# A change to a kernel

A Trainium2 kernel in raw Bass. Each change is traced through the code before it is run; then its result is given, and at the end why.

## The inputs

From the reference program:

~~~python
D_MODEL = 1024
BATCH = 1
SEQ = 512
DEPTH = 1
HEAD_DIM = 64
N_MIXERS = 4
GROUP_WIDTH = D_MODEL // N_MIXERS
N_GROUP_HEADS = GROUP_WIDTH // HEAD_DIM
BLOCK = 128
RMS_EPS = 1e-6
SWA_WINDOW = 128
SWA_KV_HEADS = N_GROUP_HEADS // 2
POOL_WINDOWS = (2, 4, 8, 16)
POOL_GROUP_CH = GROUP_WIDTH // len(POOL_WINDOWS)
CMP_LEN = 32
CMP_STRIDE = 16
SEL_BLOCK = 64
NSA_TOP_N = 16
NSA_WINDOW = 512
NSA_FORCE = 1e4
DN_CONV = 4
DN_CHUNK = 64
N_EXPERT_GROUPS = 4
EXPERTS_PER_GROUP = 4
EXPERT_TOP_K = 2
D_EXPERT = D_MODEL // 2
IN_SIZES = (GROUP_WIDTH, SWA_KV_HEADS * HEAD_DIM, SWA_KV_HEADS * HEAD_DIM,
            GROUP_WIDTH,
            GROUP_WIDTH, 6 * HEAD_DIM, 3 * N_GROUP_HEADS,
            3 * GROUP_WIDTH, GROUP_WIDTH, N_GROUP_HEADS, N_GROUP_HEADS)
IN_WIDTH = sum(IN_SIZES)
IN_OFFSETS = tuple(int(o) for o in np.cumsum(IN_SIZES)[:-1])
kernel_name = 'hybrid_parallel_heads_hier_moe'
F32 = jnp.float32
~~~

The reference program's inputs, by name, type and shape:

~~~text
x: float32 [1, 512, 1024]
c: float32 [1, 1024]
norm_mix: float32 [1, 1024]
norm_ffn: float32 [1, 1024]
final_norm: float32 [1024]
w_ada: float32 [1, 1024, 6144]
b_ada: float32 [1, 6144]
w_in: float32 [1, 1024, 2452]
w_out: float32 [1, 1024, 1024]
attn_sink: float32 [1, 4]
w_pool: float32 [1, 4, 64, 64]
pool_scale: float32 [1, 256]
cmp_pos: float32 [1, 2, 32, 64]
cmp_w1: float32 [1, 2, 2048, 64]
cmp_w2: float32 [1, 2, 64, 64]
conv_w: float32 [1, 4, 768]
a_log: float32 [1, 4]
dt_bias: float32 [1, 4]
dn_norm: float32 [1, 64]
w_route_group: float32 [1, 1024, 4]
b_route_group: float32 [1, 4]
w_route_expert: float32 [1, 1024, 16]
b_route_expert: float32 [1, 16]
w_gate: float32 [1, 4, 4, 1024, 512]
w_up: float32 [1, 4, 4, 1024, 512]
w_down: float32 [1, 4, 4, 512, 1024]
~~~

## The kernel

This version passes the check below. Parts that the changes do not touch are left out, as marked.

~~~python
from contextlib import ExitStack
import concourse.bass as bass
from concourse import mybir
F32 = mybir.dt.float32
BF16 = mybir.dt.bfloat16
I32 = mybir.dt.int32
U32 = mybir.dt.uint32
ALU = mybir.AluOpType
ACT = mybir.ActivationFunctionType
AX = mybir.AxisListType
P = 128
D = 1024
KT = D // P
S = 512
ST = S // P
HD = 64
H = 4
GW = 256
IN_SIZES = dict(aq=256, ak=128, av=128, pool=256, cq=256, ckv=384, cg=12, dqkv=768, dz=256, db=4, da=4)
OFF = {}
_o = 0
for _n, _w in IN_SIZES.items():
    OFF[_n] = _o
    _o += _w
IN_W = _o
CONV = 4
POOLW = (2, 4, 8, 16)
CMP_LEN, CMP_STRIDE = 32, 16
NCMP = (S - CMP_LEN) // CMP_STRIDE + 1
CH = 64
NCH = S // CH
G, EG = 4, 4
E = G * EG
F = 512
FT = F // P
EXTRA = 7
ROWS = (E + EXTRA) * P
EPS = 1e-6
NEG = -1e30
ZBA = 256 + 8
NTOK = ZBA
class Link:
    def __init__(self, eng, done):
        self.eng, self.done, self.n = eng, done, 0
    def __call__(self, ins):
        self.n += 1
        ins.then_inc(self.done, 1)
        self.eng.wait_ge(self.done, self.n)
def sbuf_map(nc):
    base = 16512
    ctx_tensors = {}
    def at(name, off, shape, dt=F32):
        n = 4 if dt in (F32, I32, U32) else 2
        for x in shape[1:]:
            n *= x
        assert base + off + n <= 229368, (name, off, n)
        ctx_tensors[name] = nc.alloc_sbuf_tensor_at(name, shape, dt, offset=base + off)
        spans.append((name, off, n))
        return off + (n + 31) // 32 * 32
    spans = []
    K = 1024
# ... lines 62 to 93 left out
    RX = R1 + 80 * K
# ... lines 95 to 99 left out
    RN = RX + 16 * K
# ... lines 101 to 109 left out
    RH = RN + 16 * K
# ... lines 111 to 179 left out
def build(nc, A, out):
    ctx = ExitStack()
    T = sbuf_map(nc)
# ... lines 183 to 197 left out
    cT, csil = stat("cT", KT), stat("csil", KT)
    mod = stat("mod", 48)
    A1, A2 = stat("A1", KT), stat("A2", KT)
    ss, rstd = stat("ss", ST), stat("rstd", ST)
    ss2, rstd2 = stat("ss2", ST), stat("rstd2", ST)
    sinkb, alogb, dtb = stat("sinkb", H), stat("alogb", H), stat("dtb", H)
# ... lines 204 to 219 left out
    PS = [ctx.enter_context(nc.psum_tensor(f"ps{i}", [P, 512], F32)) for i in range(8)]
    sems = {}
    dve_link, pool_link = [None], [None]
    def sem(name):
        if name not in sems:
            sems[name] = ctx.enter_context(nc.semaphore(name))
        return sems[name]
    W = T["win"]
    CC = (T["cc"], T["cc1"])
    idf, idb, cols = T["idf"], T["idb"], T["cols"]
    def in_cols(name, a=0, n=P):
        return lambda k: W[:, k, OFF[name] + a:OFF[name] + a + n]
    MOVED = {"aq": ((0, 0), (2, 1), (1, 2), (3, 3)), "ckv": ((2, 2), (4, 3), (3, 4), (5, 5))}
# ... lines 233 to 243 left out
    NI = len(items)
    PB = 6
    out_count = []
    seen = {"act": 0, "dve": 0}
    for it in items:
        seen[it[2]] += 1
        out_count.append((it[2], seen[it[2]]))
    ZBA_OUT = 6 + ST - 1
    GSUM = PS[6][:, 64:128]
    def bank_empty(eng, n):
        who, k = out_count[n]
        eng.wait_ge(sem("proj_out_" + who), k)
    def all_out(eng, n):
        for who in ("act", "dve"):
            k = max([c for w, c in out_count[:n + 1] if w == who])
            eng.wait_ge(sem("proj_out_" + who), k)
    def empty_item(eng, scalar, n):
# ... lines 261 to 271 left out
        elif name == "v":
            parts = [(T["va"][:, j, :], bank[:, 0:P]), (T["vsw"][:, j, :], bank[:, P:2 * P]),
                     (T["cg"][:, j, :], bank[:, 2 * P:2 * P + 12])]
        elif name != "ksw":
            dst = T[name][:, j, :]
        if name == "ksw":
            lo, hi = slice(0, HD), slice(HD, P)
            parts = [(T["kselT"][lo, 0, :], bank[lo, :]), (T["kselT"][hi, 0, :], bank[lo, :]),
                     (T["kwinT"][lo, 0, :], bank[hi, :]), (T["kwinT"][hi, 0, :], bank[hi, :])]
        elif name != "v":
            parts = [(dst, src)]
        for n_part, (d, s) in enumerate(parts):
            if scalar:
                ins = nc.scalar.activation(d, s, ACT.Copy, scale=scale)
            elif scale != 1.0:
                ins = nc.vector.tensor_scalar(d, s, scale, None, ALU.mult)
            else:
                ins = nc.vector.tensor_copy(d, s)
        ins.then_inc(signal, 1)
    HP_CHUNKS = 512 // P
    ada_v = A["w_ada"][0].rearrange("(p k) n -> p k n", k=KT)
    win_v = A["w_in"][0].rearrange("(k p) n -> p k n", p=P)
    WIN_GROUPS = [(OFF["dqkv"], OFF["dz"]), (OFF["dz"], IN_W), (OFF["ckv"], OFF["dqkv"]),
                  (OFF["cq"], OFF["ckv"]), (0, OFF["cq"])]
    GROUP_DMAS = (1, 1, 6, 1, 5)
    GROUP_OF = {"cin": 0, "zba": 1, "kcvT": 2, "ksw": 2, "cqT": 3, "aqT": 4, "akT": 4, "plT": 4, "v": 4}
    HPS = 12
    def ada_slot(n):
        if n == 2:
            return T["ada2"][:], sem("ada_in2"), 16
        slot = n if n < 2 else (n + 1) % 2
        return T["ada"][:, slot], sem(f"ada_in{slot}"), 16 * max(1, (n + 1) // 2)
    groups = [("swa", h) for h in range(H)]
    for pair in range(2):
        for kind in ("cmp", "sel", "win"):
            for h in (2 * pair, 2 * pair + 1):
                groups.append((kind, h))
    units = []
    for gi, (kind, h) in enumerate(groups):
        for i in range(ST):
            j0 = max(i - 1, 0) if kind == "swa" else 0
            nk = NCMP if kind == "cmp" else (i + 1 - j0) * P
            units.append((gi, kind, h, i, j0, nk))
    NU = len(units)
    SLOTS = NU // ST
    SCORE, PROB_T, YBANK = PS[5], PS[6], PS[7]
    BANK_DONE = {1: 0, 3: 1, 9: 4, 15: 5}
    def q_of(kind, h, i):
        tok = slice(i * P, (i + 1) * P)
        if kind == "swa":
            pb = HD * (h // 2)
            return T["aqT"][pb:pb + HD, h % 2, tok], pb
        pb = HD * (h % 2)
        return T["cqT"][pb:pb + HD, h // 2, tok], pb
# ... lines 326 to 343 left out
    def act_compress(act):
        act.wait_ge(sem("hid_mm"), 1)
        nc.scalar.activation(T["hid"][:, 0:NCMP], SCORE[:, 0:NCMP], ACT.Silu).then_inc(sem("hid"), 1)
    def dve_compress(dve):
        v = nc.vector
        dve.wait_ge(sem("kc_mm"), 1)
        v.tensor_copy(T["kc"][:, 0:NCMP], SCORE[:, HD:HD + NCMP])
        v.tensor_copy(T["vc"][0:NCMP, :], SCORE[0:NCMP, P:P + HD]).then_inc(sem("kc_out"), 1)
# ... lines 352 to 407 left out
    def dve_attention_start(dve):
        v = nc.vector
        v.tensor_scalar(nsink, sinkb, -1.0, None, ALU.mult).then_inc(sem("cnt"), 1)
        dve.wait_ge(sem("scalars"), 4)
        dve.wait_ge(sem("cnt"), 2)
    def dve_attention_step(dve, s):
        v = nc.vector
        link = dve_link[0]
# ... lines 416 to 448 left out
    def act_attention_step(act, s):
        a = nc.scalar
        if s < NU:
# ... lines 452 to 461 left out
            a.activation(T["pr"][:, s % 2, 0:nk], SCORE[:, 0:nk], ACT.Exp, bias=m,
                         accum_out=den[:, s % 2:s % 2 + 1]).then_inc(sem("exp"), 1)
        if 2 <= s < NU + 2:
            w = s - 2
# ... lines 466 to 477 left out
    def pe_pool_products(pe):
        t = nc.tensor
        pe.wait_ge(sem("pool_d"), 4)
        pe.wait_ge(sem("exp"), NU)
        for c in range(2):
            for b in range(2):
                pb = slice(HD * b, HD * b + HD)
                ins = t.matmul(PS[2 + 2 * c + b][pb, :], T["wpool"][pb, c, :], T["pd"][pb, c, :], start=True, stop=True)
        ins.then_inc(sem("pool_mm"), 1)
    def dve_pool_output(dve):
        v = nc.vector
        dve.wait_ge(sem("pool_mm"), 1)
        for c in range(2):
            for b in range(2):
                pb = slice(HD * b, HD * b + HD)
                v.tensor_scalar(T["yT"][pb, 2 + c, :], PS[2 + 2 * c + b][pb, :], cols[pb, 64 + c:65 + c], None,
                                ALU.mult).then_inc(sem("y_out"), 1)
    def act_dn_norm(act):
        act.wait_ge(sem("var"), 3)
        nc.scalar.activation(rso, sso, ACT.Sqrt).then_inc(sem("sd"), 1)
    def pool_compress(pool):
        g = nc.gpsimd
        all_out(pool, NI - 1)
        x = T["kcvT"][:, 0, :].rearrange("p (n l) -> p n l", l=CMP_STRIDE)
        for b in range(2):
            pos = cols[:, 91 + CMP_STRIDE * b:91 + CMP_STRIDE * (b + 1)]
            ins = g.tensor_tensor(T["kpos"][:, b, :].rearrange("p (n l) -> p n l", l=CMP_STRIDE), x,
                                  pos.unsqueeze(1).broadcast_to([P, S // CMP_STRIDE, CMP_STRIDE]), ALU.add)
        ins.then_inc(sem("kpos"), 1)
    def pool_windows(pool, n):
        g = nc.gpsimd
        link = pool_link[0]
# ... lines 510 to 527 left out
    xn2_d = nc.dram_tensor("xn2_rows", [S, D], F32).ap()
    yo_d = nc.dram_tensor("expert_rows", [ROWS, D], F32).ap()
# ... lines 530 to 532 left out
    NPAIR = E // 2
    def load_gate_up(q, e, b):
        for n, v in enumerate((wg_v, wu_v)):
            q.dma_start(gu[b][:, n], v[e]).then_inc(sem(f"gu_in{b}"), 16)
    def load_down(q, e, b):
        q.dma_start(dn[b][:], wd_v[e]).then_inc(sem(f"dn_in{b}"), 16)
    def sync_moe(sp):
# ... lines 540 to 546 left out
        for i in range(ST):
            if i == 3:
                sp.wait_ge(sem("oproj_mm"), ST)
                load_gate_up(sp, 1, 1)
            sp.wait_ge(sem("xn2"), i + 1)
            sp.dma_start(xn2_d[i * P:(i + 1) * P, :], T["xn2"][:, i % 2, :]).then_inc(sem(f"xn2_st{i % 2}"), 16)
        sp.dma_start(T["fnb"][:], A["final_norm"].partition_broadcast(P)).then_inc(sem("fn_in"), 16)
        with sp.Fori(0, NPAIR - 1) as j:
            for b in range(2):
# ... lines 556 to 565 left out
        for i in range(ST):
            sp.wait_ge(sem("final"), i + 1)
            sp.dma_start(out[0, i * P:(i + 1) * P, :], T["x2"][:, i, :]).then_inc(sem("out_st"), 16)
        sp.wait_ge(sem("out_st"), 16 * ST)
    def pe_rows(pe, n, b, came):
        pe.wait_ge(sem(f"xg_in{b}"), came)
        pe.wait_ge(sem("xgT_a"), n)
        pe.wait_ge(sem("xgT_d"), n)
        for k in range(KT):
            ins = nc.tensor.transpose(PS[6 + k // 4][:, (k % 4) * P:(k % 4 + 1) * P],
                                      T["xg"][:, b, k * P:(k + 1) * P], idf[:])
        ins.then_inc(sem("xg_tr"), 1)
    def pe_gate_up(pe, n, b, came):
        pe.wait_ge(sem(f"gu_in{b}"), came)
        pe.wait_ge(sem("xgT_a"), n + 1)
        pe.wait_ge(sem("xgT_d"), n + 1)
        for k in range(KT):
            for w in range(2):
                ins = nc.tensor.matmul(PS[2 * b + w][:, :], T["xgT"][:, k, :], gu[b][:, w, k, :], start=(k == 0),
                                       stop=(k == KT - 1))
        ins.then_inc(sem("gu_mm"), 1)
    def pe_hidden(pe, n, b):
        pe.wait_ge(sem("hidm"), n + 1)
        for f in range(FT):
            ins = nc.tensor.transpose(PS[2 * b][:, f * P:(f + 1) * P], T["hidm"][:, f * P:(f + 1) * P], idf[:])
        ins.then_inc(sem("hid_tr"), 1)
    def pe_down(pe, n, b, came, first=False):
        pe.wait_ge(sem("hidT"), n + 1)
        pe.wait_ge(sem(f"dn_in{b}"), came)
        if not first:
            pe.wait_ge(sem("yo_d"), n)
        for f in range(FT):
            for w in range(2):
                ins = nc.tensor.matmul(PS[4 + w][:, :], T["hidT"][:, f, :], dn[b][:, f, w * 512:(w + 1) * 512],
                                       start=(f == 0), stop=(f == FT - 1))
        ins.then_inc(sem("dn_mm"), 1)
    def act_rows(act, n):
        act.wait_ge(sem("xg_tr"), n + 1)
        for k in range(4):
            ins = nc.scalar.activation(T["xgT"][:, k, :], PS[6][:, k * P:(k + 1) * P], ACT.Identity,
                                       scale=A2[:, k:k + 1], bias=mod[:, 24 + k:25 + k])
        ins.then_inc(sem("xgT_a"), 1)
    def act_silu(act, n, b):
        act.wait_ge(sem("gu_mm"), n + 1)
        nc.scalar.activation(T["sg"][:], PS[2 * b][:, :], ACT.Silu).then_inc(sem("sg"), 1)
    def act_hidden(act, n, b):
        act.wait_ge(sem("hid_tr"), n + 1)
        nc.scalar.activation(T["hidT"][:].rearrange("p a b -> p (a b)"), PS[2 * b][:, :],
                             ACT.Copy).then_inc(sem("hidT"), 1)
    def act_output(act, n):
        act.wait_ge(sem("yo_d"), n + 1)
        act.dma_start(yo_d.rearrange("(t p) d -> t p d", p=P)[n], T["yo"][:]).then_inc(sem("yo_st"), 16)
    def dve_rows(dve, n):
        dve.wait_ge(sem("xg_tr"), n + 1)
        for k in range(4, KT):
            ins = nc.vector.tensor_scalar(T["xgT"][:, k, :], PS[7][:, (k - 4) * P:(k - 3) * P], A2[:, k:k + 1],
                                          mod[:, 24 + k:25 + k], ALU.mult, ALU.add)
        ins.then_inc(sem("xgT_d"), 1)
    def dve_product(dve, n, b):
        dve.wait_ge(sem("sg"), n + 1)
        nc.vector.tensor_tensor(T["hidm"][:], T["sg"][:], PS[2 * b + 1][:, :], ALU.mult).then_inc(sem("hidm"), 1)
    def dve_output(dve, n, first=False):
        dve.wait_ge(sem("dn_mm"), n + 1)
        if not first:
            dve.wait_ge(sem("yo_st"), n * 16)
        for w in range(2):
            c = slice(w * 512, (w + 1) * 512)
            ins = nc.vector.tensor_tensor(T["yo"][:, c], PS[4 + w][:, :], T["g2b"][:, c], ALU.mult)
        ins.then_inc(sem("yo_d"), 1)
    def extras(eng, body):
        eng.wait_ge(sem("route_i"), 1)
        n_extra = eng.value_load(T["route_i"][0:1, 0:1], min_val=0, max_val=EXTRA)
        for x in range(EXTRA):
            with eng.If(n_extra > x):
                body(x, E + x)
    Y_ORDER = (0, 1, 4, 5, 2, 3, 6, 7)
    def output_products(i, ks):
        for k in ks:
            for n in range(2):
                ins = nc.tensor.matmul(PS[2 * (i % 2) + n][:, :], T["yT"][:, k, i * P:(i + 1) * P],
                                       T["wout"][:, k, n * 512:(n + 1) * 512], start=(k == Y_ORDER[0]),
                                       stop=(k == Y_ORDER[-1]))
        return ins
    def pe_output_start(pe):
        pe.wait_ge(sem("wout_in"), 16)
        pe.wait_ge(sem("wT_out"), ST)
        pe.wait_ge(sem("o_out"), ST)
        pe.wait_ge(sem("y_att"), 4)
        output_products(0, Y_ORDER[:4])
        pe.wait_ge(sem("y_out"), 4)
        output_products(0, Y_ORDER[4:KT - 2])
    def pe_moe(pe):
        t = nc.tensor
        pe.wait_ge(sem("wr_in"), 64)
        pe.wait_ge(sem("y_out"), 6)
        pe.wait_ge(sem("y_att"), 4)
        for k in range(KT):
            t.matmul(PS[7][:, 80:100], mod[:, 24 + k:25 + k].broadcast_to([P, P]), T["wr"][:, k, :], start=(k == 0),
                     stop=(k == KT - 1))
        for i in range(ST + 1):
            if i < ST:
                if i >= 2:
                    pe.wait_ge(sem("x2"), i - 1)
                output_products(i, Y_ORDER if i else Y_ORDER[KT - 2:]).then_inc(sem("oproj_mm"), 1)
            if i >= 1:
                w = i - 1
                pe.wait_ge(sem("xn2"), w + 1)
                if w:
                    pe.wait_ge(sem("x2T"), 2 * w)
                for k in range(KT):
                    ins = t.transpose(PS[4 + k // 4][:, (k % 4) * P:(k % 4 + 1) * P],
                                      T["xn2"][:, w % 2, k * P:(k + 1) * P], idf[:])
                ins.then_inc(sem("x2_tr"), 1)
                pe.wait_ge(sem("x2T"), 2 * w + 2)
                pe.wait_ge(sem("wrA"), 1)
                lg = PS[7][:, w * 20:w * 20 + 20]
                for k in range(KT):
                    ins = t.matmul(lg, T["x2T"][:, k, :], T["wrA"][:, k, :], start=(k == 0), stop=(k == KT - 1))
                ins.then_inc(sem("logit_mm"), 1)
        pe.wait_ge(sem("chosen"), 1)
        ch = T["chosen"]
        rank = PS[6][:, 0:(ST + 1) * E]
        t.matmul(rank, T["before"][:], ch[:].rearrange("p i e -> p (i e)"), start=True, stop=False)
        for i in range(1, ST + 1):
# ... lines 690 to 714 left out
        def extra(x, n):
            pe_rows(pe, n, 0, 16 * (NPAIR + x + 1))
            pe_gate_up(pe, n, 0, 32 * (NPAIR + x + 1))
            pe_hidden(pe, n, 0)
            pe_down(pe, n, 0, 16 * (NPAIR + x + 1))
        extras(pe, extra)
    def pe_rows_first(pe):
        pe.wait_ge(sem("xg_in0"), 16)
        for k in range(KT):
            ins = nc.tensor.transpose(PS[6 + k // 4][:, (k % 4) * P:(k % 4 + 1) * P], T["xg"][:, 0, k * P:(k + 1) * P],
                                      idf[:])
        ins.then_inc(sem("xg_tr"), 1)
    def act_moe(act):
        a = nc.scalar
        for i in range(ST):
            act.wait_ge(sem("x2"), i + 1)
            if i:
                act.wait_ge(sem("ss"), ST + i)
            a.activation(T["sqs"][:], T["x2"][:, i, :], ACT.Square, accum_out=ss2[:, i:i + 1]).then_inc(sem("ss"), 1)
            act.wait_ge(sem("var"), 3 + i + 1)
            a.activation(rstd2[:, i:i + 1], ss2[:, i:i + 1], ACT.Sqrt).then_inc(sem("sd"), 1)
            act.wait_ge(sem("x2_tr"), i + 1)
            if i:
                act.wait_ge(sem("logit_mm"), i)
            for n in range(2):
                a.activation(T["x2T"][:, 4 * n:4 * n + 4, :].rearrange("p a b -> p (a b)"), PS[4 + n][:, :],
                             ACT.Copy).then_inc(sem("x2T"), 1)
        act.wait_ge(sem("exp_in"), 1)
        a.activation(T["eg"][:], T["eg"][:], ACT.Exp).then_inc(sem("exp_out"), 1)
        act.wait_ge(sem("exp_in"), 2)
        a.activation(T["ed"][:], T["ed"][:], ACT.Exp).then_inc(sem("exp_out"), 1)
        load_down(act, 1, 1)
        act_rows(act, 0)
        act_silu(act, 0, 0)
        act_rows(act, 1)
        with act.Fori(0, NPAIR - 1) as j:
            for n, b in ((j * 2 + 1, 1), (j * 2 + 2, 0)):
                act_hidden(act, n - 1, 1 - b)
                act_silu(act, n, b)
                act_rows(act, n + 1)
# ... lines 755 to 762 left out
        def extra(x, n):
            act_rows(act, n)
            act_silu(act, n, 0)
            act_hidden(act, n, 0)
            act_output(act, n)
        extras(act, extra)
        for i in range(ST):
            act.wait_ge(sem("x3"), i + 1)
            if i:
                act.wait_ge(sem("ss"), 2 * ST + i)
            a.activation(T["sqs"][:], T["x2"][:, i, :], ACT.Square, accum_out=ss[:, i:i + 1]).then_inc(sem("ss"), 1)
            act.wait_ge(sem("var"), 3 + ST + i + 1)
            a.activation(rstd[:, i:i + 1], ss[:, i:i + 1], ACT.Sqrt).then_inc(sem("sd"), 1)
    def dve_moe(dve):
        v = nc.vector
        link = dve_link[0]
        dve.wait_ge(sem("wr_in"), 64)
        v.tensor_tensor(T["wrA"][:], T["wr"][:], A2.unsqueeze(2).broadcast_to([P, KT, 20]),
                        ALU.mult).then_inc(sem("wrA"), 1)
        dve.wait_ge(sem("gb"), 4)
        for i in range(ST):
            dve.wait_ge(sem("oproj_mm"), i + 1)
            dve.wait_ge(sem("xr_in"), 16)
            for n in range(2):
                link(v.tensor_tensor(T["x2"][:, i, n * 512:(n + 1) * 512], PS[2 * (i % 2) + n][:, :],
                                     T["g1b"][:, n * 512:(n + 1) * 512], ALU.mult))
            v.tensor_tensor(T["x2"][:, i, :], T["x2"][:, i, :], T["xr"][:, i], ALU.add).then_inc(sem("x2"), 1)
            c = slice(i, i + 1)
            dve.wait_ge(sem("ss"), ST + i + 1)
            v.tensor_scalar(ss2[:, c], ss2[:, c], 1.0 / D, EPS, ALU.mult, ALU.add).then_inc(sem("var"), 1)
            dve.wait_ge(sem("sd"), 3 + i + 1)
            link(v.reciprocal(rstd2[:, c], rstd2[:, c]))
            if i >= 2:
                dve.wait_ge(sem("x2_tr"), i - 1)
                dve.wait_ge(sem(f"xn2_st{i % 2}"), 16)
            v.tensor_scalar(T["xn2"][:, i % 2, :], T["x2"][:, i, :], rstd2[:, c], None, ALU.mult).then_inc(sem("xn2"), 1)
        dve.wait_ge(sem("logit_mm"), ST)
        lg = T["lg"]
        link(v.memset(T["chosen"][:, ST, :], 0.0))
        link(v.tensor_tensor(T["rb"][:], T["rb"][:], PS[7][:, 80:100], ALU.add))
        link(v.tensor_tensor(lg[:], PS[7][:, 0:ST * 20].rearrange("p (i e) -> p i e", i=ST),
                             T["rb"][:].unsqueeze(1).broadcast_to([P, ST, 20]), ALU.add))
        rg, mx, t4, mn, jm = lg[:, :, 0:G], T["mx"][:], T["t4"][:], T["mn"][:], T["jm"][:]
        def wide(x, n=4):
            return x.unsqueeze(2).broadcast_to([P, ST, n])
        def top(src, first):
            link(v.tensor_reduce(mx, src, AX.X, ALU.max))
            link(v.tensor_tensor(t4, src, wide(mx), ALU.is_equal))
            link(v.tensor_tensor(t4, t4, jm.unsqueeze(1).broadcast_to([P, ST, 4]), ALU.mult))
            link(v.tensor_reduce(mn, t4, AX.X, ALU.min))
            link(v.tensor_tensor(first, jm.unsqueeze(1).broadcast_to([P, ST, 4]), wide(mn), ALU.is_equal))
        ohg, oh1, oh2, le, m1 = (T[n][:] for n in ("ohg", "oh1", "oh2", "le", "m1"))
        top(rg, ohg)
        v.tensor_tensor(T["eg"][:], rg, wide(mx), ALU.subtract).then_inc(sem("exp_in"), 1)
        e16 = T["e16"]
        e4 = e16[:].rearrange("p i (g e) -> p i g e", g=G)
        link(v.tensor_tensor(e4, lg[:, :, G:20].rearrange("p i (g e) -> p i g e", g=G),
                             ohg.unsqueeze(3).broadcast_to([P, ST, G, EG]), ALU.mult))
        link(v.tensor_reduce(le, e16[:].rearrange("p i (g e) -> p i e g", g=G), AX.X, ALU.add))
        top(le, oh1)
# ... lines 823 to 893 left out
        def extra(x, n):
            dve_rows(dve, n)
            dve_product(dve, n, 0)
            dve_output(dve, n)
# ... lines 898 to 900 left out
        for i in range(ST + 1):
# ... lines 902 to 910 left out
            c, x = slice(i, i + 1), T["x2"][:, i, :]
            dve.wait_ge(sem("ss"), 2 * ST + i + 1)
            v.tensor_scalar(ss[:, c], ss[:, c], 1.0 / D, EPS, ALU.mult, ALU.add).then_inc(sem("var"), 1)
            dve.wait_ge(sem("sd"), 3 + ST + i + 1)
            link(v.reciprocal(rstd[:, c], rstd[:, c]))
            v.scalar_tensor_tensor(x, x, rstd[:, c], T["fnb"][:], ALU.mult, ALU.mult).then_inc(sem("final"), 1)
# ... lines 917 to 922 left out
        def gather(n):
            g.indirect_dma_start(T["xg"][:, n % 2 if n < E else 0, :], None, xn2_d,
                                 at(ap=T["list"][:, n:n + 1], axis=0)).then_inc(
                sem(f"xg_in{n % 2 if n < E else 0}"), 16)
# ... lines 927 to 930 left out
        def extra(x, n):
            pool.wait_ge(sem("xg_tr"), n)
            gather(n)
            pool.wait_ge(sem("yo_st"), 16 * (n + 1))
# ... lines 935 to 941 left out
    def _(sp):
        def load_ada(n):
            if n >= 3:
                sp.wait_ge(sem("ada_used"), {3: 1, 4: 2}.get(n, n - 1))
            to, signal, _ = ada_slot(n)
            sp.dma_start(to, ada_v[:, :, n * 512:(n + 1) * 512]).then_inc(signal, 16)
        sp.dma_start(cT, A["c"][0].rearrange("(p k) -> p k", k=KT)).then_inc(sem("c_in"), 16)
        sp.dma_start(T["x"][:], A["x"][0].rearrange("(i p) d -> p i d", p=P)).then_inc(sem("x_in"), 16)
        for n in range(4):
            load_ada(n)
        for g, (a, b) in enumerate(WIN_GROUPS):
            moved = {0: "aq", OFF["ckv"]: "ckv"}.get(a)
            if moved:
                for f, to in MOVED[moved]:
                    f, to = a + HD * f, a + HD * to
                    sp.dma_start(W[:, :, to:to + HD], win_v[:, :, f:f + HD]).then_inc(sem(f"win_in{g}"), 16)
                if moved == "ckv":
                    sp.dma_start(W[:, :, a:a + P], win_v[:, :, a:a + P]).then_inc(sem(f"win_in{g}"), 16)
                a += IN_SIZES[moved]
            sp.dma_start(W[:, :, a:b], win_v[:, :, a:b]).then_inc(sem(f"win_in{g}"), 16)
        sp.wait_ge(sem("xT"), KT)
        for name, o in (("g1b", 2 * D), ("g2b", 5 * D)):
            sp.dma_start(T[name][:], A["b_ada"][0, o:o + D].partition_broadcast(P)).then_inc(sem("gb_in"), 16)
        for n in range(4, HPS):
            load_ada(n)
        sp.wait_ge(sem("proj_mm"), NI)
        w1v = A["cmp_w1"][0].rearrange("b (l d) e -> b d l e", d=HD)
        sp.dma_start(T["w1"][0:HD], w1v[0]).then_inc(sem("w1_in"), 16)
        sp.dma_start(T["w1"][HD:P], w1v[1]).then_inc(sem("w1_in"), 16)
        sp.dma_start(T["w2"][0:HD], A["cmp_w2"][0, 0]).then_inc(sem("w1_in"), 16)
        sp.dma_start(T["w2"][HD:P], A["cmp_w2"][0, 1]).then_inc(sem("w1_in"), 16)
        sp.wait_ge(sem("kc_out"), 1)
        sp.dma_start(T["wout"][:], A["w_out"][0].rearrange("(k p) n -> p k n", p=P)).then_inc(sem("wout_in"), 16)
        sync_moe(sp)
    @block.gpsimd
    def _(pool):
        link = pool_link[0] = Link(pool, sem("pool_step"))
        g = nc.gpsimd
        def select(t, pattern, base, cm, fill, op=ALU.is_ge):
            link(g.affine_select(out=t, in_=t, pattern=pattern, compare_op=op, fill=fill, base=base,
                                 channel_multiplier=cm))
        for t in (idf[:], idb[:]):
            link(g.memset(t, 0.0))
            select(t, [[-1, P]], 0, 1, 1.0, ALU.not_equal)
# ... lines 986 to 1027 left out
            g.tensor_scalar(T["hT"][:, k, :], T["hT"][:, k, :], A1[:, k:k + 1], mod[:, k:k + 1],
                            ALU.mult, ALU.add).then_inc(sem("hT_pool"), 1)
        link(g.memset(T["zero"][:], 0.0))
        for x in range(EXTRA):
            r = (E + x) * P
            g.dma_start(yo_d[r:r + P, :].rearrange("p (a b) -> p a b", b=P),
                        T["zero"][:].unsqueeze(1).broadcast_to([P, D // P, P])).then_inc(sem("yo_zero"), 16)
        pool.wait_ge(sem("dtok_out"), 6)
        for n in range(2):
# ... lines 1037 to 1040 left out
        def sl_decays(i):
            if i >= 1:
                pool.wait_ge(sem("dec_mm"), i)
            g.tensor_tensor(T["asl"][:], T["sl"][:].unsqueeze(1).broadcast_to([P, H, P]),
                            ga[:, i, :].unsqueeze(2).broadcast_to([P, H, P]), ALU.mult).then_inc(sem("asl"), 1)
        for i in range(ST):
            def scaled(dst, src, col):
                o = T[dst][:, i, :].rearrange("p (h d) -> p h d", h=H)
                x = T["dtok"][:, i, src * GW:(src + 1) * GW].rearrange("p (h d) -> p h d", h=H)
                return g.tensor_tensor(o, x, col.unsqueeze(2).broadcast_to([P, H, HD]), ALU.mult)
# ... lines 1051 to 1059 left out
            for lv in range(1, 6):
                pool.wait_ge(sem("low"), i + 1)
                if lv >= 3:
                    pool.wait_ge(sem("y_mm"), 5 * i + lv - 2)
                elif i >= 1:
                    pool.wait_ge(sem("y_mm"), 5 * i)
                g.tensor_tensor(CC[lv % 2][:], T["low"][:], T["lev"][:, lv].unsqueeze(1).broadcast_to([P, H, P]),
                                ALU.mult).then_inc(sem("cc"), 1)
            pool_windows(pool, i)
        pool_moe(pool)
    @block.scalar
    def _(act):
        link = Link(act, sem("act_step"))
        a = nc.scalar
        rows = T["small"]
        q = sem("small_in")
        act.dma_start(T["small"][0:48, :], A["b_ada"][0].rearrange("(r c) -> r c", c=P)).then_inc(q, 16)
        act.dma_start(T["small"][48:56, :], A["norm_mix"][0].rearrange("(r c) -> r c", c=P)).then_inc(q, 16)
        act.dma_start(T["small"][56:64, :], A["norm_ffn"][0].rearrange("(r c) -> r c", c=P)).then_inc(q, 16)
        act.dma_start(T["small"][64:66, :], A["pool_scale"][0].rearrange("(r c) -> r c", c=P)).then_inc(q, 16)
        act.dma_start(T["small"][66:90, :], A["conv_w"][0].rearrange("j (r c) -> (j r) c", c=P)).then_inc(q, 16)
        for b in range(2):
            act.dma_start(T["small"][90:91, HD * b:HD * b + HD], A["dn_norm"]).then_inc(q, 16)
            act.dma_start(T["small"][91:123, HD * b:HD * b + HD], A["cmp_pos"][0, b]).then_inc(q, 16)
        for n, (t, name) in enumerate(((sinkb, "attn_sink"), (alogb, "a_log"), (dtb, "dt_bias"))):
            act.dma_start(t, A[name][0].partition_broadcast(P)).then_inc(sem("bc_in"), 16)
        for b in range(2):
            act.dma_start(T["wpool"][HD * b:HD * b + HD],
                          A["w_pool"][0].rearrange("(c b) i o -> b i c o", b=2)[b]).then_inc(sem("bc_in"), 16)
        act.dma_start(T["wr"][:, :, 0:G], A["w_route_group"][0].rearrange("(k p) e -> p k e", p=P)).then_inc(sem("wr_in"), 16)
        act.dma_start(T["wr"][:, :, G:20], A["w_route_expert"][0].rearrange("(k p) e -> p k e", p=P)).then_inc(sem("wr_in"), 16)
        act.dma_start(T["rb"][:, 0:G], A["b_route_group"][0].partition_broadcast(P)).then_inc(sem("wr_in"), 16)
        act.dma_start(T["rb"][:, G:20], A["b_route_expert"][0].partition_broadcast(P)).then_inc(sem("wr_in"), 16)
        act.wait_ge(sem("c_in"), 16)
        a.activation(csil, cT, ACT.Silu).then_inc(sem("csil"), 1)
        for i in range(ST):
            act.wait_ge(sem("x_in"), 16)
            if i:
                act.wait_ge(sem("ss"), i)
            a.activation(T["hT"][:, 0:2, :].rearrange("p a b -> p (a b)"), T["x"][:, i, :], ACT.Square,
                         accum_out=ss[:, i:i + 1]).then_inc(sem("ss"), 1)
        act.wait_ge(sem("var"), 1)
        a.activation(rstd, ss, ACT.Sqrt).then_inc(sem("sd"), 1)
        for k in range(KT):
            act.wait_ge(sem("xT"), k + 1)
            a.activation(T["hT"][:, k, :], PS[k % 4][:, :], ACT.Copy).then_inc(sem("xT_out"), 1)
        def silu_conv(c):
            act.wait_ge(sem("conv_done"), c + 1)
            a.activation(T["cout"][:, c % 2, :], T["cout"][:, c % 2, :], ACT.Silu).then_inc(sem("conv_silu"), 1)
        for n in range(NI):
            if items[n][2] == "act":
                act.wait_ge(sem("proj_mm"), n + 1)
                empty_item(act, True, n)
            if 2 <= n < 8:
                silu_conv(n - 2)
            if n == ZBA_OUT:
                all_out(act, ZBA_OUT)
                act.wait_ge(sem("bc_in"), 80)
                zb = T["zba"]
                a.activation(beta, zb[:, :, GW:GW + H], ACT.Sigmoid).then_inc(sem("scalars"), 1)
                a.activation(zb[:, :, 0:GW], zb[:, :, 0:GW], ACT.Silu).then_inc(sem("scalars"), 1)
                a.activation(negA, alogb, ACT.Exp).then_inc(sem("scalars"), 1)
            if n == ZBA_OUT + 1:
                act.wait_ge(sem("sp_abs"), 1)
# ... lines 1124 to 1126 left out
            if n == ZBA_OUT + 4:
                act.wait_ge(sem("sq_sum"), 2)
                act.wait_ge(sem("var"), 2)
                a.activation(rqk, sqk, ACT.Sqrt).then_inc(sem("sd"), 1)
                act.wait_ge(sem("g_mm"), 1)
                a.activation(egc.rearrange("p a b -> p (a b)"), GSUM[:, 0:16], ACT.Exp)
# ... lines 1133 to 1172 left out
    GB = {4: ("g1b", 0), 5: ("g1b", 1), 10: ("g2b", 0), 11: ("g2b", 1)}
    @block.vector
    def _(dve):
        v = nc.vector
        link = dve_link[0] = Link(dve, sem("dve_step"))
        def ada_sum(n):
            o = T[f"acc{n % 2}"][:]
            piece, signal, came = ada_slot(n)
            dve.wait_ge(signal, came)
            if n >= 2:
                dve.wait_ge(sem("ada_mm"), n - 1)
            link(v.tensor_scalar(o, piece[:, 0, :], csil[:, 0:1], None, ALU.mult))
            for k in range(1, KT):
                ins = v.scalar_tensor_tensor(o, piece[:, k, :], csil[:, k:k + 1], o, ALU.mult, ALU.add)
                if k < KT - 1:
                    link(ins)
            ins.then_inc(sem("ada_used"), 1)
        dve.wait_ge(sem("csil"), 1)
        ada_sum(0)
        dve.wait_ge(sem("ss"), ST)
        v.tensor_scalar(ss, ss, 1.0 / D, EPS, ALU.mult, ALU.add).then_inc(sem("var"), 1)
        dve.wait_ge(sem("sd"), 1)
        link(v.reciprocal(rstd, rstd))
        for i in range(ST):
# ... lines 1197 to 1209 left out
            v.tensor_scalar(T["hT"][:, k, :], T["hT"][:, k, :], A1[:, k:k + 1], mod[:, k:k + 1],
                            ALU.mult, ALU.add).then_inc(sem("hT_dve"), 1)
        for b in range(2):
            dve.wait_ge(sem("xT"), KT)
            v.memset(T["cin"][:, b, 0:CONV], 0.0).then_inc(sem("cin_pad"), 1)
        dve.wait_ge(sem("masks"), 2)
        v.reciprocal(poolrec, poolrec).then_inc(sem("cnt"), 1)
# ... lines 1217 to 1229 left out
        def log_decays_in():
            all_out(dve, ZBA_OUT)
            dve.wait_ge(sem("bc_in"), 80)
            za = T["zba"][:, :, GW + H:GW + 2 * H]
            link(v.tensor_tensor(sp1, za, dtb.unsqueeze(1).broadcast_to([P, ST, H]), ALU.add))
            v.scalar_tensor_tensor(sp2, sp1, -1.0, sp1, ALU.mult, ALU.min).then_inc(sem("sp_abs"), 1)
        def log_decays():
            dve.wait_ge(sem("sp_ln"), 1)
            link(v.scalar_tensor_tensor(sp1, sp1, 0.0, sp2, ALU.max, ALU.add))
            dve.wait_ge(sem("scalars"), 3)
            v.scalar_tensor_tensor(ga, sp1, -1.0, negA.unsqueeze(1).broadcast_to([P, ST, H]), ALU.mult,
                                   ALU.mult).then_inc(sem("ga"), 1)
        def square_sums():
            dve.wait_ge(sem("qk_sq"), 2)
            for n in range(2):
                v.tensor_reduce(sqk[:, :, 4 * n:4 * n + 4], T["sq"][:, n].rearrange("p i (h d) -> p i h d", h=H),
                                AX.X, ALU.add).then_inc(sem("sq_sum"), 1)
            dve.wait_ge(sem("sq_sum"), 2)
            v.tensor_scalar(sqk, sqk, 1e-6, None, ALU.add).then_inc(sem("var"), 1)
        rq, rk = rqk[:, :, 0:4], rqk[:, :, 4:8]
        def token_scales():
            dve.wait_ge(sem("sd"), 2)
            link(v.reciprocal(rqk, rqk))
            link(v.tensor_scalar(rq, rq, 0.125, None, ALU.mult))
            dve.wait_ge(sem("g_exp"), 1)
            dve.wait_ge(sem("scalars"), 1)
            link(v.tensor_tensor(rqe, rq, egc, ALU.mult))
            link(v.tensor_tensor(rkd, rk, kdec, ALU.mult))
            link(v.tensor_tensor(rkbe, rk, egc, ALU.mult))
            v.tensor_tensor(rkbe, rkbe, beta, ALU.mult).then_inc(sem("d_scales"), 1)
# ... lines 1260 to 1296 left out
        def flat(t):
            return t[:].rearrange("p a b -> p (a b)")
        def output_squares(i):
            dve.wait_ge(sem("o_out"), i + 1)
            o = T["osb"][:, i, :]
            link(v.tensor_tensor(T["qd"][:, i, :], o, o, ALU.mult))
            link(v.tensor_reduce(sso[:, i, :], T["qd"][:, i, :].rearrange("p (h d) -> p h d", h=H), AX.X, ALU.add))
            link(v.tensor_tensor(o, o, T["zba"][:, i, 0:GW], ALU.mult))
        for i in range(ST):
# ... lines 1306 to 1320 left out
            link(v.scalar_tensor_tensor(tt[:], low[:], -1.0, T["lev"][:, 0].unsqueeze(1).broadcast_to([P, H, P]),
                                        ALU.mult, ALU.mult))
            v.tensor_tensor(tt[:], tt[:], idf[:].unsqueeze(1).broadcast_to([P, H, P]), ALU.add).then_inc(sem("tt"), 1)
            dve.wait_ge(sem("kk_mm"), 2 * i + 2)
            v.tensor_tensor(flat(T["dec"]), PS[3][:, :], flat(T["dec"]), ALU.mult).then_inc(sem("intra"), 1)
# ... lines 1326 to 1359 left out
        output_squares(ST - 1)
        v.tensor_scalar(sso, sso, 1.0 / HD, EPS, ALU.mult, ALU.add).then_inc(sem("var"), 1)
        dve_pool_output(dve)
        dve.wait_ge(sem("sd"), 3)
        link(v.reciprocal(rso, rso))
        for i in range(ST):
            o = T["osb"][:, i, :].rearrange("p (h d) -> p h d", h=H)
            v.tensor_tensor(o, o, rso[:, i, :].unsqueeze(2).broadcast_to([P, H, HD]), ALU.mult).then_inc(sem("o_tok"), 1)
        for c in range(2):
            dve.wait_ge(sem("o_tr"), c + 1)
# ... lines 1370 to 1372 left out
    def _(pe):
        t = nc.tensor
        pe.wait_ge(sem("ident"), 2)
        for k in range(KT):
# ... lines 1377 to 1379 left out
            for i in range(ST):
                ins = t.transpose(PS[k % 4][:, i * P:(i + 1) * P], T["xn"][:, i, k * P:(k + 1) * P], idf[:])
            ins.then_inc(sem("xT"), 1)
        pe.wait_ge(sem("small_in"), 16 * 9)
        t.transpose(PS[7][:, 0:123], T["small"][0:123, :], idf[0:123, 0:123]).then_inc(sem("small_tr"), 1)
        def ada(hp):
            pe.wait_ge(sem("ada_used"), hp + 1)
            acc = T[f"acc{hp % 2}"][:]
            if hp in GB:
                if hp > 4:
                    pe.wait_ge(sem("gb"), {5: 1, 10: 2, 11: 3}[hp])
                ins = t.matmul(PS[7][:, :], T["ones"][:], acc, start=True, stop=True)
            else:
                for c in range(HP_CHUNKS):
                    ins = t.matmul(PS[6][:, 4 * hp + c:4 * hp + c + 1], acc[:, c * P:(c + 1) * P],
                                   T["ones"][:, 0:1], start=True, stop=True)
            ins.then_inc(sem("ada_mm"), 1)
        for hp in range(4):
            ada(hp)
        for n, (name, j, _) in enumerate(items):
            pe.wait_ge(sem(f"win_in{GROUP_OF[name]}"), 16 * GROUP_DMAS[GROUP_OF[name]])
            if n == 0:
                pe.wait_ge(sem("hT_dve"), KT // 2)
                pe.wait_ge(sem("hT_pool"), KT // 2)
            if n >= PB:
                bank_empty(pe, n - PB)
            bank = PS[n % PB]
            if name in ("zba", "v"):
                tok = slice(j * P, (j + 1) * P)
                if name == "zba":
                    cuts = [(bank[:, 0:ZBA], lambda k: W[:, k, OFF["dz"]:OFF["dz"] + ZBA])]
                else:
                    cuts = [(bank[:, 0:P], in_cols("av")), (bank[:, P:2 * P], in_cols("ckv", 4 * HD)),
                            (bank[:, 2 * P:2 * P + 12], in_cols("cg", 0, 12))]
                for o, w in cuts:
                    for k in range(KT):
                        ins = t.matmul(o, T["hT"][:, k, tok], w(k), start=(k == 0), stop=(k == KT - 1))
            else:
                w = {"cin": in_cols("dqkv", P * j), "kcvT": in_cols("ckv"), "ksw": in_cols("ckv", 2 * HD),
                     "cqT": in_cols("cq", P * j), "aqT": in_cols("aq", P * j), "akT": in_cols("ak"),
                     "plT": in_cols("pool", P * j)}[name]
                for k in range(KT):
                    ins = t.matmul(bank[:, :], w(k), T["hT"][:, k, :], start=(k == 0), stop=(k == KT - 1))
# ... lines 1423 to 1556 left out
_NAMES = ["x", "c", "norm_mix", "norm_ffn", "final_norm", "w_ada", "b_ada", "w_in", "w_out", "attn_sink", "w_pool",
          "pool_scale", "cmp_pos", "cmp_w1", "cmp_w2", "conv_w", "a_log", "dt_bias", "dn_norm", "w_route_group",
          "b_route_group", "w_route_expert", "b_route_expert", "w_gate", "w_up", "w_down"]
def kernel(**inputs):
# ... lines 1561 to 1565 left out
    for name in _NAMES:
        a = np.ascontiguousarray(inputs[name])
        arrays["in_" + name] = a
        views[name] = nc.dram_tensor("in_" + name, a.shape, mybir.dt.from_np(a.dtype), kind="ExternalInput").ap()
    out = nc.dram_tensor("out_y", (1, S, D), F32, kind="ExternalOutput").ap()
# ... lines 1571 to 1574 left out
~~~

## The check

Each version is built for the chip and then run in the instruction-level simulator with its race detector on. The run must end, and the outputs must be finite and agree with the reference within bounds. A version can fail by a data race, a semaphore race, a deadlock, NaN or inf, wrong values, a read of memory that it has not written, or a refusal by the build. The simulator fills memory that was never written with NaN and refuses most reads of bytes that still belong to an earlier tile.

## Change 1, to the kernel above

~~~diff
--- before.py
+++ after.py
@@ -291,10 +291,10 @@
     HP_CHUNKS = 512 // P
     ada_v = A["w_ada"][0].rearrange("(p k) n -> p k n", k=KT)
     win_v = A["w_in"][0].rearrange("(k p) n -> p k n", p=P)
-    WIN_GROUPS = [(OFF["dqkv"], OFF["dz"]), (OFF["dz"], IN_W), (OFF["ckv"], OFF["dqkv"]),
+    WIN_GROUPS = [(OFF["dqkv"], OFF["dqkv"] + 2 * P), (OFF["dqkv"] + 2 * P, OFF["dz"]), (OFF["dz"], IN_W), (OFF["ckv"], OFF["dqkv"]),
                   (OFF["cq"], OFF["ckv"]), (0, OFF["cq"])]
-    GROUP_DMAS = (1, 1, 6, 1, 5)
-    GROUP_OF = {"cin": 0, "zba": 1, "kcvT": 2, "ksw": 2, "cqT": 3, "aqT": 4, "akT": 4, "plT": 4, "v": 4}
+    GROUP_DMAS = (1, 1, 1, 6, 1, 5)
+    GROUP_OF = {"cin": 1, "zba": 2, "kcvT": 3, "ksw": 3, "cqT": 4, "aqT": 5, "akT": 5, "plT": 5, "v": 5}
     HPS = 12
     def ada_slot(n):
         if n == 2:
@@ -669,12 +669,12 @@
                 output_products(i, Y_ORDER if i else Y_ORDER[KT - 2:]).then_inc(sem("oproj_mm"), 1)
             if i >= 1:
                 w = i - 1
-                pe.wait_ge(sem("xn2"), w + 1)
+                pe.wait_ge(sem("x2"), w + 1)
                 if w:
                     pe.wait_ge(sem("x2T"), 2 * w)
                 for k in range(KT):
                     ins = t.transpose(PS[4 + k // 4][:, (k % 4) * P:(k % 4 + 1) * P],
-                                      T["xn2"][:, w % 2, k * P:(k + 1) * P], idf[:])
+                                      T["x2"][:, w, k * P:(k + 1) * P], idf[:])
                 ins.then_inc(sem("x2_tr"), 1)
                 pe.wait_ge(sem("x2T"), 2 * w + 2)
                 pe.wait_ge(sem("wrA"), 1)
@@ -731,14 +731,14 @@
             if i:
                 act.wait_ge(sem("ss"), ST + i)
             a.activation(T["sqs"][:], T["x2"][:, i, :], ACT.Square, accum_out=ss2[:, i:i + 1]).then_inc(sem("ss"), 1)
-            act.wait_ge(sem("var"), 3 + i + 1)
-            a.activation(rstd2[:, i:i + 1], ss2[:, i:i + 1], ACT.Sqrt).then_inc(sem("sd"), 1)
             act.wait_ge(sem("x2_tr"), i + 1)
             if i:
                 act.wait_ge(sem("logit_mm"), i)
             for n in range(2):
                 a.activation(T["x2T"][:, 4 * n:4 * n + 4, :].rearrange("p a b -> p (a b)"), PS[4 + n][:, :],
                              ACT.Copy).then_inc(sem("x2T"), 1)
+            act.wait_ge(sem("var"), 3 + i + 1)
+            a.activation(rstd2[:, i:i + 1], ss2[:, i:i + 1], ACT.Sqrt).then_inc(sem("sd"), 1)
         act.wait_ge(sem("exp_in"), 1)
         a.activation(T["eg"][:], T["eg"][:], ACT.Exp).then_inc(sem("exp_out"), 1)
         act.wait_ge(sem("exp_in"), 2)
@@ -793,15 +793,16 @@
             dve.wait_ge(sem("sd"), 3 + i + 1)
             link(v.reciprocal(rstd2[:, c], rstd2[:, c]))
             if i >= 2:
-                dve.wait_ge(sem("x2_tr"), i - 1)
                 dve.wait_ge(sem(f"xn2_st{i % 2}"), 16)
             v.tensor_scalar(T["xn2"][:, i % 2, :], T["x2"][:, i, :], rstd2[:, c], None, ALU.mult).then_inc(sem("xn2"), 1)
         dve.wait_ge(sem("logit_mm"), ST)
         lg = T["lg"]
         link(v.memset(T["chosen"][:, ST, :], 0.0))
         link(v.tensor_tensor(T["rb"][:], T["rb"][:], PS[7][:, 80:100], ALU.add))
-        link(v.tensor_tensor(lg[:], PS[7][:, 0:ST * 20].rearrange("p (i e) -> p i e", i=ST),
-                             T["rb"][:].unsqueeze(1).broadcast_to([P, ST, 20]), ALU.add))
+        for i in range(ST):
+            ins = v.scalar_tensor_tensor(lg[:, i, :], PS[7][:, i * 20:(i + 1) * 20], rstd2[:, i:i + 1], T["rb"][:],
+                                         ALU.mult, ALU.add)
+        link(ins)
         rg, mx, t4, mn, jm = lg[:, :, 0:G], T["mx"][:], T["t4"][:], T["mn"][:], T["jm"][:]
         def wide(x, n=4):
             return x.unsqueeze(2).broadcast_to([P, ST, n])
@@ -1071,7 +1072,8 @@
     def _(act):
         link = Link(act, sem("act_step"))
         a = nc.scalar
-        rows = T["small"]
+        act.wait_ge(sem("c_in"), 16)
+        a.activation(csil, cT, ACT.Silu).then_inc(sem("csil"), 1)
         q = sem("small_in")
         act.dma_start(T["small"][0:48, :], A["b_ada"][0].rearrange("(r c) -> r c", c=P)).then_inc(q, 16)
         act.dma_start(T["small"][48:56, :], A["norm_mix"][0].rearrange("(r c) -> r c", c=P)).then_inc(q, 16)
@@ -1081,17 +1083,6 @@
         for b in range(2):
             act.dma_start(T["small"][90:91, HD * b:HD * b + HD], A["dn_norm"]).then_inc(q, 16)
             act.dma_start(T["small"][91:123, HD * b:HD * b + HD], A["cmp_pos"][0, b]).then_inc(q, 16)
-        for n, (t, name) in enumerate(((sinkb, "attn_sink"), (alogb, "a_log"), (dtb, "dt_bias"))):
-            act.dma_start(t, A[name][0].partition_broadcast(P)).then_inc(sem("bc_in"), 16)
-        for b in range(2):
-            act.dma_start(T["wpool"][HD * b:HD * b + HD],
-                          A["w_pool"][0].rearrange("(c b) i o -> b i c o", b=2)[b]).then_inc(sem("bc_in"), 16)
-        act.dma_start(T["wr"][:, :, 0:G], A["w_route_group"][0].rearrange("(k p) e -> p k e", p=P)).then_inc(sem("wr_in"), 16)
-        act.dma_start(T["wr"][:, :, G:20], A["w_route_expert"][0].rearrange("(k p) e -> p k e", p=P)).then_inc(sem("wr_in"), 16)
-        act.dma_start(T["rb"][:, 0:G], A["b_route_group"][0].partition_broadcast(P)).then_inc(sem("wr_in"), 16)
-        act.dma_start(T["rb"][:, G:20], A["b_route_expert"][0].partition_broadcast(P)).then_inc(sem("wr_in"), 16)
-        act.wait_ge(sem("c_in"), 16)
-        a.activation(csil, cT, ACT.Silu).then_inc(sem("csil"), 1)
         for i in range(ST):
             act.wait_ge(sem("x_in"), 16)
             if i:
@@ -1103,6 +1094,15 @@
         for k in range(KT):
             act.wait_ge(sem("xT"), k + 1)
             a.activation(T["hT"][:, k, :], PS[k % 4][:, :], ACT.Copy).then_inc(sem("xT_out"), 1)
+        for n, (t, name) in enumerate(((sinkb, "attn_sink"), (alogb, "a_log"), (dtb, "dt_bias"))):
+            act.dma_start(t, A[name][0].partition_broadcast(P)).then_inc(sem("bc_in"), 16)
+        for b in range(2):
+            act.dma_start(T["wpool"][HD * b:HD * b + HD],
+                          A["w_pool"][0].rearrange("(c b) i o -> b i c o", b=2)[b]).then_inc(sem("bc_in"), 16)
+        act.dma_start(T["wr"][:, :, 0:G], A["w_route_group"][0].rearrange("(k p) e -> p k e", p=P)).then_inc(sem("wr_in"), 16)
+        act.dma_start(T["wr"][:, :, G:20], A["w_route_expert"][0].rearrange("(k p) e -> p k e", p=P)).then_inc(sem("wr_in"), 16)
+        act.dma_start(T["rb"][:, 0:G], A["b_route_group"][0].partition_broadcast(P)).then_inc(sem("wr_in"), 16)
+        act.dma_start(T["rb"][:, G:20], A["b_route_expert"][0].partition_broadcast(P)).then_inc(sem("wr_in"), 16)
         def silu_conv(c):
             act.wait_ge(sem("conv_done"), c + 1)
             a.activation(T["cout"][:, c % 2, :], T["cout"][:, c % 2, :], ACT.Silu).then_inc(sem("conv_silu"), 1)
@@ -1397,7 +1397,8 @@
         for hp in range(4):
             ada(hp)
         for n, (name, j, _) in enumerate(items):
-            pe.wait_ge(sem(f"win_in{GROUP_OF[name]}"), 16 * GROUP_DMAS[GROUP_OF[name]])
+            group = GROUP_OF[name] if n >= 2 else 0
+            pe.wait_ge(sem(f"win_in{group}"), 16 * GROUP_DMAS[group])
             if n == 0:
                 pe.wait_ge(sem("hT_dve"), KT // 2)
                 pe.wait_ge(sem("hT_pool"), KT // 2)
~~~

### Trace

1. The diff in order.
   - `WIN_GROUPS`: the first column group splits in two, and `GROUP_DMAS` and `GROUP_OF` shift by one. Semaphores `win_in0` to `win_in5`.
   - `pe_moe`: the wait goes from `xn2` to `x2`. The transposes read `T["x2"][:, w]` into PS[4], PS[5].
   - `act_moe`: the `var` wait and the Sqrt into `rstd2` move behind the two `x2T` copies.
   - `dve_moe`: the `x2_tr` wait goes away. `lg` is formed by four `scalar_tensor_tensor` with `rstd2`.
   - scalar block: the `csil` activation moves up, `rows` goes, and nine DMAs (`bc_in`, `wr_in`) move behind the `xT` copies.
   - PE projection: `group` is 0 for n < 2.

2. Column groups. Offsets: aq 0, ak 256, av 384, pool 512, cq 768, ckv 1024, cg 1408, dqkv 1420, dz 2188, db 2444, da 2448, IN_W 2452. The groups are now 1420–1676, 1676–2188, 2188–2452, 1024–1420, 768–1024, 0–768. Only a = 1024 and a = 0 match the `moved` dictionary, now g = 3 and g = 5. For g = 3: four moved pieces, `W[:, :, a:a + P]`, then 1408–1420, six DMAs. For g = 5: four pieces plus 256–768, five. This matches `(1, 1, 1, 6, 1, 5)`. The full multiple of 16 is awaited on each, which the Trainium skill's DMA page requires before data counts as landed.

3. Do items 0 and 1 read only columns 1420–1676? The list `items` is left out. `silu_conv(n - 2)` for n = 2..7 and `ZBA_OUT = 6 + ST - 1` place six cin items first, then four zba. With j = 0 and 1, `in_cols("dqkv", P * j)` reads 1420–1548 and 1548–1676: inside group 0. Item 2 reads 1676–1804 behind `win_in1` >= 16, and item 5 ends at 2188. zba reads 2188–2452 behind `win_in2`. `v` reads `ckv` and `cg` under group 5, where PE has waited on group 3 only if a ksw or kcvT item came earlier. Group order is unchanged in the items list, so that relation is the same as the old 4 versus 2. The printed order hints support j = 0, 1, but the list itself is not shown.

4. Router arithmetic. The old value was (x2 · rstd2) times wrA plus `rb`, where `rb` takes in PS[7][:, 80:100]. The new value is rstd2 · (x2 times wrA) + rb. Token i sits on the partition axis of both `PS[7][:, i * 20:(i + 1) * 20]` and `rstd2[:, i:i + 1]`, so the per-partition scalar belongs to the right token. The shift term stays unscaled, as it must. Only fp32 rounding moves.

5. PE side. At w = 0: `x2` >= 1 follows the add that finishes `T["x2"][:, 0]`. Could PS[4] and PS[5] still be in use, now that the later `xn2` wait is gone? PE's pool products wrote them after `exp` >= NU; their DVE reads carry `y_out`, and `pe.wait_ge(sem("y_out"), 6)` stands before the loop. At w = 1: `x2T` >= 2 says ACT has emptied both banks. At w = 3: `x2T` >= 6. The `x2T` buffer itself is rewritten only after `logit_mm` >= i. No in-between writer of `T["x2"]` exists in the printed lines: DVE's later tiles use other i, and the updates after routing follow `logit_mm` >= ST.

6. Can the new order in ACT close a cycle? Trip i = 0: `x2` 1, Square gives `ss` 5, ACT waits `x2_tr` 1. PE does `output_products(1)` with no x2 wait, then waits `x2` 1 (met), transposes, raises `x2_tr`. ACT copies, `x2T` 2. DVE meanwhile has `ss` 5 and raises `var` to 4; ACT takes Sqrt, `sd` 4; DVE goes on. Trip i = 2: DVE raised `x2` to 3; PE needs `x2` >= 2 for `output_products(3)`, then 3. ACT's `logit_mm` 2 needs `x2T` 4, given in trip 1. Trip 3: PE's last round has no product and needs only `x2` 4 and `x2T` 6. DVE never waits on anything behind `sd` 3+i+1, so every wait has an earlier source.

7. Removed `x2_tr` wait: PE no longer reads `xn2`. Slot 0 is reused at i = 2 behind `xn2_st0` >= 16, slot 1 at i = 3 behind `xn2_st1` >= 16. SP stores tiles 0 and 1 before its i == 3 wait for `oproj_mm`, so both counts come. Tiles 2 and 3 push these semaphores to 32 only after DVE has written those slots, so a value of 16 is unambiguous.

8. New DVE instructions. One PSUM tensor input, one SBUF tensor, a [P, 1] scalar, fp32 SBUF output, all from partition 0: legal, and no cross-quadrant pair. `rb` is final behind its `link`; `rstd2` behind `link(v.reciprocal(...))`. The four outputs are disjoint. Does `link(ins)` on the fourth cover the first three? The Trainium skill describes VectorE as a strict FIFO with the pipeline emptied after each op, so the fourth completing implies the others. PS[7] is idle: `logit_mm` >= ST.

9. Moved DMAs. `bc_in` totals 5 × 16 = 80 and `wr_in` 4 × 16 = 64, still the awaited counts. ACT issues them before its own `bc_in` wait at `ZBA_OUT`. Before that, ACT waits `xT` 1..8, which PE raises from `xn`, `ident` and `xT_out`. `small_in` is issued earlier, so `small_tr` does not depend on the moved block. `wpool` is read by PE after `exp` >= NU, and ACT passed `bc_in` 80 earlier. `wr` and `rb` are read behind `wr_in` 64. Can a late write land on bytes in other use? These buffers formerly had to keep their data from the start, so any other writer in the interval would have spoilt them. Reads of `sinkb` in `dve_attention_start` come after DVE's `bc_in` wait if `log_decays_in` runs first; the call sites are left out.

10. Early `csil`: `c_in` 16 comes from SP's first DMA, which waits for nothing on ACT. `small` is merely issued later, and PE waits 9 × 16 = 144 on 5 + 4 = 9 DMAs. Whether `rows` is used in lines 1124–1126 or 1133–1172 is not shown; every printed use writes `T["small"]`.

11. Parts left out that could matter: `items`, the address map, `pool_moe`, DVE lines 1197–1209. None of the printed lines leads to a failure. The riskiest new access is PE's transposition of `T["x2"][:, w]` ahead of the normalisation, closed by `pe.wait_ge(sem("x2"), w + 1)`; next is the early read of W for items 0 and 1, closed by `win_in0` if these are cin 0 and 1. The forecast is a pass.

Verdict before the run: it passes the check (chance of passing: 86 in 100).

### Result

The version passed the check.

## Why change 1 passed

A near version failed with a semaphore race:

~~~text
SemaphoreRace: PE (I-3424) waits for semaphore $106 win_in0 >= 16, which can be met by SP (I-203) (incremented it to 16) and also by SP (I-205) (incremented it to 48): on hardware the wait may pass after either.
~~~

From that version to this one (the hunks that bear on the fault; 2 others are left out):

~~~diff
--- before.py
+++ after.py
@@ -292,8 +292,8 @@
     ada_v = A["w_ada"][0].rearrange("(p k) n -> p k n", k=KT)
     win_v = A["w_in"][0].rearrange("(k p) n -> p k n", p=P)
-    WIN_GROUPS = [(OFF["dqkv"], OFF["dz"]), (OFF["dz"], IN_W), (OFF["ckv"], OFF["dqkv"]),
+    WIN_GROUPS = [(OFF["dqkv"], OFF["dqkv"] + 2 * P), (OFF["dqkv"] + 2 * P, OFF["dz"]), (OFF["dz"], IN_W), (OFF["ckv"], OFF["dqkv"]),
                   (OFF["cq"], OFF["ckv"]), (0, OFF["cq"])]
-    GROUP_DMAS = (3, 1, 6, 1, 5)
-    GROUP_OF = {"cin": 0, "zba": 1, "kcvT": 2, "ksw": 2, "cqT": 3, "aqT": 4, "akT": 4, "plT": 4, "v": 4}
+    GROUP_DMAS = (1, 1, 1, 6, 1, 5)
+    GROUP_OF = {"cin": 1, "zba": 2, "kcvT": 3, "ksw": 3, "cqT": 4, "aqT": 5, "akT": 5, "plT": 5, "v": 5}
     HPS = 12
     def ada_slot(n):
@@ -960,8 +960,4 @@
                     sp.dma_start(W[:, :, a:a + P], win_v[:, :, a:a + P]).then_inc(sem(f"win_in{g}"), 16)
                 a += IN_SIZES[moved]
-            if g == 0:
-                for a in range(a, b - 2 * P, 2 * P):
-                    sp.dma_start(W[:, :, a:a + 2 * P], win_v[:, :, a:a + 2 * P]).then_inc(sem("win_in0"), 16)
-                a += 2 * P
             sp.dma_start(W[:, :, a:b], win_v[:, :, a:b]).then_inc(sem(f"win_in{g}"), 16)
         sp.wait_ge(sem("xT"), KT)
@@ -1402,6 +1398,6 @@
             ada(hp)
         for n, (name, j, _) in enumerate(items):
-            group = GROUP_OF[name]
-            pe.wait_ge(sem(f"win_in{group}"), 16 * (GROUP_DMAS[group] if group else j // 2 + 1))
+            group = GROUP_OF[name] if n >= 2 else 0
+            pe.wait_ge(sem(f"win_in{group}"), 16 * GROUP_DMAS[group])
             if n == 0:
                 pe.wait_ge(sem("hT_dve"), KT // 2)
~~~

The easiest place to break was the early start on `W`: items 0 and 1 multiply before all of the first column group has landed. The rule comes from the DMA skill page: transfers run on up to 16 engines that finish independently, so when several in flight share one semaphore, a count below their total names none of them.

Here columns 1420 to 1676 are the only DMA on `win_in0`, and 1676 to 2188 the only one on `win_in1`. With `GROUP_DMAS = (1, 1, 1, 6, 1, 5)` and `16 * GROUP_DMAS[group]`, each wait asks for everything its semaphore ever receives. Items 0 and 1 take group 0 by `group = GROUP_OF[name] if n >= 2 else 0`, and later `cin` items take group 1.

The near version put three 256-column DMAs on `win_in0` and waited for `16 * (... j // 2 + 1)`, so 16, 32 or 48. The message shows the wait `win_in0 >= 16` met by I-203 or by I-205, which took it to 48; these are likely the first and third pieces. The third could release the matmul over columns not yet landed. On a chip the page supports the same danger, but that was not run. The original kernel was protected by a single DMA and a wait for 16.

The trace in hindsight. The forecast was right. Steps 2 and 3 decided it: the recounted offsets, one DMA on each new semaphore, and a wait for its full total. Steps 6 and 8 hold false words. Step 6: "DVE never waits on anything behind `sd` 3+i+1"; `xn2_st{i % 2}` >= 16 follows it at i = 2 and 3, and step 7 itself supplies their source. Also in step 6, "needs only `x2` 4 and `x2T` 6" holds for the transposes alone: the logit products of that round wait for `x2T` >= 8 and `wrA` >= 1 too, which ACT's copies of trip 3 and DVE's earlier `wrA` product supply. Step 8: "with the pipeline emptied after each op"; the VectorE page calls that a start-to-start gap, not a visibility fence, and lets an instruction that is not held start earlier. The pass settles in the simulator that items 0 and 1 are covered and that the reordered `act_moe` ends, not the chip's ordering. Steps 3, 9 and 10 leaned on left-out lines, above all `items`.

To carry over. When a load is split so that work can start on its first part, check that every wait asks for the full total of its semaphore, or that each increment it does not count is ordered after the wait or after the increments it counts; if an earlier part is to be awaited alone while later parts are in flight with no such order, it needs a semaphore of its own.
